# A change to a kernel

A Trainium2 kernel in Tile. Each change is traced through the code before it is run; then its result is given, and at the end why.

## The inputs

From the reference program:

~~~python
D_MODEL = 1024
BATCH = 1
SEQ = 1024
DEPTH = 1
DEC_BATCH = 8
DEC_SEQ = 8
PAST_LEN = 8192
PAGE_SIZE = 128
N_MIXERS = 4
G = D_MODEL // N_MIXERS
N_BLOCKS = 10
D_IN = N_BLOCKS * G
SC_WIDTH = 3
POOL_WINDOWS = (2, 4, 8, 16)
N_POOL = len(POOL_WINDOWS)
POOL_CH = G // N_POOL
POOL_BUF = max(POOL_WINDOWS) - 1
HGRN_HEADS = 4
HGRN_DK = G // HGRN_HEADS
HGRN_DV = G // HGRN_HEADS
HGRN_CHUNK = 64
CONF_WIDTH = 31
D_FF = -(-8 * D_MODEL // (3 * 256)) * 256
EPS = 1e-6
F_MIN = 1e-20
kernel_name = 'hybrid_shortconv_pool_hgrn2_conformer_step'
_drawn_inputs = setup_inputs
def setup_inputs(seed: int = 0) -> dict:
    key = jax.random.key(seed)
    ks = jax.random.split(key, 32)
    def nrm(k, shape, s):
        return jax.random.normal(k, shape, jnp.float32) * s
    def gain(k, shape):
        return 1.0 + 0.05 * jax.random.normal(k, shape, jnp.float32)
    return {
        'x_prompt': nrm(ks[0], (BATCH, SEQ, D_MODEL), 1.0),
        'x_sample': nrm(ks[1], (DEC_BATCH, DEC_SEQ, D_MODEL), 1.0),
        'state_conv': nrm(ks[2], (DEC_BATCH, DEPTH, SC_WIDTH - 1, G), 1.0),
        'state_pool': nrm(ks[3], (DEC_BATCH, DEPTH, POOL_BUF, G), 1.0),
        'state_hgrn': nrm(ks[4], (DEC_BATCH, DEPTH, HGRN_HEADS, HGRN_DK, HGRN_DV), 0.5),
        'state_conf': nrm(ks[5], (DEC_BATCH, DEPTH, CONF_WIDTH - 1, G), 0.5),
        'norm_mix_pre': gain(ks[6], (DEPTH, D_MODEL)),
        'norm_mix_post': gain(ks[7], (DEPTH, D_MODEL)),
        'w_in': nrm(ks[8], (DEPTH, D_MODEL, D_IN), D_MODEL ** -0.5),
        'conv_w': nrm(ks[9], (DEPTH, SC_WIDTH, G), SC_WIDTH ** -0.5),
        'pool_w': nrm(ks[10], (DEPTH, N_POOL, POOL_CH, POOL_CH), POOL_CH ** -0.5),
        'pool_scale': gain(ks[11], (DEPTH, G)),
        'hgrn_lb': nrm(ks[12], (DEPTH, G), 0.5),
        'hgrn_norm': gain(ks[13], (DEPTH, G)),
        'conf_dw': nrm(ks[14], (DEPTH, CONF_WIDTH, G), CONF_WIDTH ** -0.5),
        'conf_b': nrm(ks[15], (DEPTH, G), 0.02),
        'conf_ln_g': gain(ks[16], (DEPTH, G)),
        'conf_ln_b': nrm(ks[17], (DEPTH, G), 0.02),
        'w_out': nrm(ks[18], (DEPTH, N_MIXERS * G, D_MODEL), (N_MIXERS * G) ** -0.5),
        'norm_ffn_pre': gain(ks[19], (DEPTH, D_MODEL)),
        'norm_ffn_post': gain(ks[20], (DEPTH, D_MODEL)),
        'w_gate': nrm(ks[21], (DEPTH, D_MODEL, D_FF), D_MODEL ** -0.5),
        'w_up': nrm(ks[22], (DEPTH, D_MODEL, D_FF), D_MODEL ** -0.5),
        'w_down': nrm(ks[23], (DEPTH, D_FF, D_MODEL), D_FF ** -0.5),
    }
def setup_inputs(seed=0):
    import zlib
    import numpy as np
    out = dict(_drawn_inputs(seed))
    spreads = {}
    factors = {'hgrn_norm': 3.449, 'conf_b': 4.77, 'conf_ln_g': 2.777, 'conf_ln_b': 8.0}
    for name, (base, spread) in spreads.items():
        noise = np.random.default_rng([zlib.crc32(name.encode()), seed]).standard_normal(out[name].shape)
        drawn = base * np.exp(spread * noise) if base else spread * noise
        out[name] = __import__('jax').numpy.asarray(drawn.astype(out[name].dtype))
    for name, factor in factors.items():
        out[name] = (out[name] * factor).astype(out[name].dtype)
    return out
~~~

## The kernel

This version passes the check below. Parts that the changes do not touch are left out, as marked.

~~~python
# ... lines 1 to 4 stand in the diff
from concourse import mybir
F32 = mybir.dt.float32
F32R = mybir.dt.float32r
I32 = mybir.dt.int32
U32 = mybir.dt.uint32
AF = mybir.ActivationFunctionType
ALU = mybir.AluOpType
AX = mybir.AxisListType
PSUM = bass.MemoryType.PSUM
P = 128
SEQ = 1024
NB, TB = 8, 8
NT = SEQ + NB * TB
D = 1024
KT = D // P
G = 256
NF = 22
# ... lines 22 to 26 left out
PW = 272
HG = [range(0, 3), range(3, 7), range(7, 11), range(11, 14), range(14, 18), range(18, 22)]
DC = [(0, 448), (448, 384), (832, 256)]
PIECES = (0, 544, 272, 816)
BIG = float(2.0 ** 33)
MAGIC = 0x5F3759DF
_PAR = [("g_mix", 8), ("g_mixpost", 8), ("g_ffn", 8), ("g_ffnpost", 8), ("conv_w", 6), ("pool_scale", 2),
# ... lines 34 to 39 left out
C_ID, C_HO, C_INV, C_SEL, C_IC, C_BM = 0, 128, 130, 132, 134, 166
NCON = 174
def body(ctx, tc, xn, xT, win, wout, wgu, wdn, par, con, msk, poolw, s_conv, s_pool, s_hgrn, s_conf,
         yT, o_conv_p, o_pool_p, o_hgrn_p, o_conf_p, o_conv_s, o_pool_s, o_hgrn_s, o_conf_s, x1d, hd):
    nc = tc.nc
    V, S, PE, GP, SY = nc.vector, nc.scalar, nc.tensor, nc.gpsimd, nc.sync
    cnt = [0]
    def T(pool, shape, tag, dt=F32, bufs=None):
        cnt[0] += 1
        kw = {} if bufs is None else {"bufs": bufs}
        return pool.tile(shape, dt, tag=tag, name=f"{tag}_{cnt[0]}", **kw)
    def TT(out, a, b, op=ALU.mult, eng=None):
        (eng or V).tensor_tensor(out, a, b, op)
    def TS(out, a, s1, s2, op0=ALU.mult, op1=ALU.add, eng=None):
        (eng or V).tensor_scalar(out=out, in0=a, scalar1=s1, scalar2=s2, op0=op0, op1=op1)
    def STT(out, a, s, b, op0=ALU.mult, op1=ALU.add, eng=None):
        (eng or V).scalar_tensor_tensor(out=out, in0=a, scalar=s, in1=b, op0=op0, op1=op1)
    def f32(ap):
        return ap.bitcast(F32)
# ... lines 59 to 66 stand in the diff
    cst = T(const, [P, NCON], "cst")
    SY.dma_start(cst, con)
    ident = cst[:, C_ID:C_ID + P]
    headones = cst[:, C_HO:C_HO + 2]
    def pc(name, i):
        return prm[:, PCOL[name] + i:PCOL[name] + i + 1]
    ones = T(const, [P, P], "ones")
    V.memset(ones, 1.0)
    XH = [T(xp, [P, NT], f"xh{k}", F32R) for k in range(KT)]
    XL = [T(xp, [P, NT], f"xl{k}", F32R) for k in range(KT)]
    def rsqrt_steps(src, shape, scale, tag):
        def t(i, dt=F32):
            return T(const, shape, f"rs_{tag}{i}", dt)
        m, h, y, a = t("m"), t("h"), t("y"), t("a")
        TS(m, src, scale, EPS)
        yield y
        TS(y.bitcast(I32), m.bitcast(I32), -0.5, float(MAGIC))
        TS(h, m, -0.5, 0.0)
        yield y
        for _ in range(3):
            TT(a, y, y)
            yield y
            TT(a, a, h)
            yield y
            STT(y, a, 1.5, y, ALU.add, ALU.mult)
            yield y
    def rsqrt(*args):
        for y in rsqrt_steps(*args):
# ... lines 95 to 101 stand in the diff
        S.copy(hl[:, 0], raw)
        TT(hl[:, 1], raw, f32(hl[:, 0]), ALU.subtract)
    def mm_part(ps, hls, k, c):
        hl, kk, (o, n) = hls[k // 4], k % 4, CH[c]
# ... lines 106 to 118 stand in the diff
        return T(smp, [P, 512], "sm")
    def mm3():
        return [T(mmp, [P, 512], "mm") for _ in CH]
    def ht(n=NT):
        return T(mp, [P, 16 + SEQ + NB * 24], "h", bufs=6)[:, :n]
    def zt(shape=None):
        return T(mp, shape or [P, NT], "z", bufs=2)
    def ut(n):
        return T(mp, [P, n], "u", bufs=2)
    ys = [T(yp, [P, NT], f"y{k}") for k in range(KT)]
    e = T(const, [P, 2], "lbe")
    mx = T(const, [P, 2], "lbm")
    V.tensor_copy(mx, prm[:, PCOL["lb"]:PCOL["lb"] + 2])
    TT(e, prm[:, PCOL["lb"]:PCOL["lb"] + 2], mx, ALU.subtract)
    S.activation(e, e, AF.Exp)
    V.reciprocal(mx, e)
# ... lines 135 to 137 left out
    TT(low, e, e, ALU.subtract)
    TS(oml, low, -1.0, 1.0)
    def tiny_stats(tiles, o, gr, scale, tag, pool, rhs=None, w=1):
        st = T(pool, [P, 512], "sm")
        if gr[-1][1] < P:
            V.memset(st[:, :w * len(gr)], 1.0)
        for i, (go, gn) in enumerate(gr):
            for j, t in enumerate(tiles):
                PE.matmul(st[:gn, i * w:(i + 1) * w], t[:, go - o:go - o + gn], ones[:, :1] if rhs is None else rhs,
                          start=j == 0, stop=j == len(tiles) - 1, skip_group_check=True)
        return rsqrt(st[:, :w * len(gr)], [P, w * len(gr)], scale, tag)
    def bcast(ps, col, n, off=0):
        PE.matmul(ps[:, off:off + n], col[:n].to_broadcast([n, P]), ident[:n, :n], start=True, stop=True,
                  skip_group_check=True)
    def groups_in(o, n):
        return [(go, gn) for go, gn in GRP if o <= go < o + n]
    wraw, wq = {}, {}
    def load_unit(n):
        wraw[n] = [load_w(win[n][:, h * 4:h * 4 + 4]) for h in range(2)]
    def prep_unit(n):
        if n not in wraw:
# ... lines 159 to 165 stand in the diff
    for c, (o, n) in enumerate(CH):
        for i, (go, gn) in enumerate(GRP):
            if o <= go < o + n:
                SY.dma_start(xs[i][:gn], xn[go:go + gn, :])
        if c != 1:
            load_unit(18 if c == 0 else 16)
    sst = [T(const, [P, 4], f"ss{c}") for c in range(3)]
    V.memset(sst[2], 1.0)
    def x_idx(c):
        o, n = CH[c]
        return [i for i, (go, gn) in enumerate(GRP) if o <= go < o + n]
    def x_sq(c):
        ss = sst[c]
        for a, i in enumerate(x_idx(c)):
            gn = GRP[i][1]
            junk = ht(D)
            S.activation(junk[:gn], xs[i][:gn], AF.Square, accum_out=ss[:gn, a:a + 1])
            yield ss
    def x_norm(c, ss):
        idx = x_idx(c)
        for r in rsqrt_steps(ss[:, :len(idx)], [P, len(idx)], 1.0 / D, f"x{CH[c][1]}"):
            yield
        for a, i in enumerate(idx):
            gn = GRP[i][1]
            TS(xs[i][:gn], xs[i][:gn], r[:gn, a:a + 1], 0.0, eng=GP if c and a % 2 else V)
            yield
    def x_split(c, k):
        o, n = CH[c]
        ps = T(mmp, [P, 512], "mm") if k % 2 and c < 2 else sm()
        for i in x_idx(c):
            go, gn = GRP[i]
            PE.transpose(ps[:, go - o:go - o + gn], xs[i][:gn, k * P:(k + 1) * P], ident[:gn, :gn])
        S.activation(XH[k][:, o:o + n], ps[:, :n], AF.Copy, scale=pc("g_mix", k))
        STT(XL[k][:, o:o + n], ps[:, :n], pc("g_mix", k), f32(XH[k][:, o:o + n]), ALU.mult, ALU.subtract)
    with tc.manual_schedule(engines={mybir.EngineType.Activation, mybir.EngineType.DVE, mybir.EngineType.PE}):
        sq = [x_sq(c) for c in range(3)]
        def steps(g, n):
            for _ in range(n):
                next(g, None)
        for ss in sq[0]:
            pass
        steps(x_norm(0, ss), 99)
        prep_unit(18)
        next(sq[1])
        ss1 = next(sq[1])
# ... lines 211 to 254 left out
    def token_stats(tiles, groups, scale, tag, rhs=None, w=1):
# ... lines 256 to 271 left out
    def evac(ps, out, func=AF.Copy):
# ... lines 273 to 313 left out
    def d_fin():
        sq = [ht(), ht()]
# ... lines 316 to 365 left out
    BW = 16 + SEQ + NB * 24
    def b_p(j, ps):
# ... lines 368 to 381 left out
        steps = 2 if j == 0 else 4
        tiles = [ht(BW) for _ in range(2)]
        for i in range(steps):
            nxt = tiles[i % 2]
            lo = 2 * sh - 1
# ... lines 387 to 428 left out
    def hgrn(j):
        f, q, v = HF[j], HQ[j], HV[j]
        S.activation(f, f, AF.Identity, scale=oml[:, j:j + 1], bias=low[:, j:j + 1])
        kk = ht()
        S.activation(kk, f, AF.Identity, scale=-1.0, bias=ones[:, :1])
# ... lines 434 to 452 left out
        for h in range(2):
            hs = slice(64 * h, 64 * h + 64)
            for hf in range(2):
                ps = sm()
                for g in range(4):
                    o = (hf * 4 + g) * P
                    PE.matmul(ps[:, g * P:(g + 1) * P], kb[hs, o:o + P], qa[hs, o:o + P], start=True, stop=True,
                              skip_group_check=True)
# ... lines 461 to 465 left out
        for h in range(2):
            hs = slice(64 * h, 64 * h + 64)
# ... lines 468 to 470 left out
        t2 = ht(NT // 2).rearrange("p (b r) -> p b r", r=2)
# ... lines 472 to 485 left out
        for b in (4, 8, 16, 32, 64):
# ... lines 487 to 491 left out
            for h in range(2):
                hs = slice(64 * h, 64 * h + 64)
                ps = sm()
                for g in range(NG):
# ... lines 496 to 498 left out
                    PE.matmul(ps[:rows, g * 64:(g + 1) * 64], kk[hs, g * P:g * P + rows], rhs, start=True, stop=True,
                              skip_group_check=True)
# ... lines 501 to 510 left out
            if b == 4:
                for h in range(2):
                    hs = slice(64 * h, 64 * h + 64)
# ... lines 514 to 528 left out
        for g in range(9):
# ... lines 530 to 532 left out
            kt = T(mp, [P, P], "khat", bufs=2)
# ... lines 534 to 541 left out
            for h in range(2):
                hs = slice(64 * h, 64 * h + 64)
                PE.matmul(op[hs, :gn], v[:gn, g, hs], attn[:gn, h, go:go + gn], start=g == 0, stop=True,
                          skip_group_check=True)
            S.copy(o_sb[:, go:go + gn], op[:, :gn])
            S.activation(sqo[:, go:go + gn], op[:, :gn], AF.Square)
            if g < 8:
# ... lines 549 to 551 left out
                for h in range(2):
                    hs = slice(64 * h, 64 * h + 64)
# ... lines 554 to 557 left out
                if g == 7:
                    for h in range(2):
                        hs = slice(64 * h, 64 * h + 64)
                        SY.dma_start(o_hgrn_p[j][hs], nx[hs, hs])
                yield 0.4
            else:
                vx = zt([64, 2, 8, 64])
                for h in range(2):
                    for b in range(NB):
                        S.activation(vx[:, h, b], v[:64, 8, 64 * h:64 * h + 64], AF.Copy,
                                     scale=cst[:64, C_BM + b:C_BM + b + 1])
                up = sm()
                for h in range(2):
                    hs = slice(64 * h, 64 * h + 64)
                    PE.matmul(up[hs, :], kt[:64, hs], vx[:, h].rearrange("p b d -> p (b d)"), start=True, stop=True,
                              skip_group_check=True)
                sn = ht(512).rearrange("p (b d) -> p b d", d=64)
                for h in range(2):
                    hs = slice(64 * h, 64 * h + 64)
                    TT(sn[hs], s0[hs, :, hs], tots[8][hs, SEQ // 8:].unsqueeze(2).to_broadcast([64, 8, 64]))
                TT(sn, sn, up.rearrange("p (b d) -> p b d", d=64), ALU.add)
                SY.dma_start(o_hgrn_s[j], sn)
                yield 1.8
        r = token_stats([sqo], GRP, 1.0 / 64, "hd", rhs=headones, w=2)
        rx = zt([P, 18, 64])
        S.copy(rx, r.unsqueeze(2).to_broadcast([P, 18, 64]))
        rx = rx.rearrange("p (g h) d -> p g (h d)", h=2)
        yield 1.5
        for c, (o, n) in enumerate(CH):
            ps = sm()
            for i, (go, gn) in enumerate(GRP):
                if o <= go < o + n:
                    PE.matmul(ps[:, go - o:go - o + gn], rx[:gn, i], ident[:gn, :gn],
                              start=True, stop=True, skip_group_check=True)
            STT(ys[4 + j][:, o:o + n], o_sb[:, o:o + n], pc("hnorm", j), ps[:, :n], ALU.mult, ALU.mult)
            yield 0.5
    def c_g(j, ps):
        z = zt()
        evac(ps, z, AF.Silu)
        for c, (o, n) in enumerate(CH):
            TT(ys[4 + j][:, o:o + n], ys[4 + j][:, o:o + n], z[:, o:o + n])
    bg = []
    def b_start(j, ps):
        for _ in b_p(j, ps):
            pass
    def pump(budget):
        while bg and budget > 0:
            try:
                budget -= next(bg[0])
            except StopIteration:
                bg.pop(0)
    units = [(18, lambda ps: d_gate(0, ps), None), (16, lambda ps: d_val(0, ps), lambda: d_conv(0)),
             (10, lambda ps: c_f(0, ps), None), (12, lambda ps: c_v(0, ps), None),
             (8, lambda ps: c_q(0, ps), lambda: hgrn(0)),
             (19, lambda ps: d_gate(1, ps), None), (17, lambda ps: d_val(1, ps), None),
             (4, lambda ps: a_u(0, ps), None), (2, lambda ps: a_c(0, ps), None), (0, lambda ps: a_b(0, ps), None),
             (6, lambda ps: b_start(0, ps), None), (7, lambda ps: b_start(1, ps), None),
             (11, lambda ps: c_f(1, ps), None), (13, lambda ps: c_v(1, ps), None),
# ... lines 616 to 621 stand in the diff
            bg.append(d_conv(1))
        if n == 14:
            bg.append(d_fin())
            pump(1e9)
        if n in pu:
            ps = pu[n]
# ... lines 628 to 685 stand in the diff
    X2 = {}
# ... lines 687 to 813 stand in the diff
                for wi, xi in ((0, 0), (0, 1), (1, 0)):
                    PE.matmul(ps[:, :PW], wop[:, wi, kk * P:(kk + 1) * P], x(kk, xi),
                              start=first and kk == 0 and wi == 0 and xi == 0, stop=kk == 3 and wi == 1,
                              skip_group_check=True)
        def buf(tag):
            return T(w3, [P, PW], tag, bufs=2)
        a11, s2, s1, a12, s3, a22, s4 = hid[i]
        prod(a, a11, "b11", True)
        p1 = buf("p1")
        S.copy(p1, a[:, :PW])
        yield
        prod(b, s2, "t2", True)
        u2 = buf("u2")
        TT(u2, b[:, :PW], p1, ALU.add)
        yield
        prod(c, s1, "t1", True)
        yield
        prod(a, a12, "b21", False)
        g0 = buf("g0")
        S.activation(g0, a[:, :PW], AF.Silu)
        yield
        prod(b, s3, "t3", False)
        u3, c22 = buf("u3"), buf("c22")
        TT(u3, b[:, :PW], p1, ALU.add)
        TT(c22, c[:, :PW], u3, ALU.add)
        yield
        prod(b, a22, "t4", False)
        TT(p1, b[:, :PW], p1, ALU.add)
        yield
        prod(c, s4, "b22", False)
        TT(u2, c[:, :PW], u2, ALU.add)
        S.activation(u2, u2, AF.Silu)
        oa, ob = PIECES[2 * pr], PIECES[2 * pr + 1]
        TT(hst[:, 0], g0, p1)
        TT(hst[:, 1], u2, c22)
        SY.dma_start(hd[i][:, oa:oa + PW], hst[:, 0])
        SY.dma_start(hd[i][:, ob:ob + PW], hst[:, 1])
        yield
# ... lines 852 to 881 stand in the diff
            raw = raw2k()[:, :n]
            SY.dma_start(raw, hd[k][:, o:o + n])
            S.copy(hl[0][:, o:o + n], raw)
            TT(hl[1][:, o:o + n], raw, f32(hl[0][:, o:o + n]), ALU.subtract)
        hops[k] = hl
# ... lines 887 to 893 stand in the diff
    def down(ps, g, wd, c, more=False, first=True):
        o, n = DC[c]
        for kk, k in enumerate(HG[g]):
            for wi, xi in ((0, 0), (0, 1), (1, 0)):
                PE.matmul(ps[:, :n], wd[:, wi, kk * P:(kk + 1) * P], hops[k][xi][:, o:o + n],
                          start=first and kk == 0 and wi == 0 and xi == 0,
                          stop=not more and k == HG[g][-1] and wi == 1)
    for k in HG[0]:
        load_h(k)
    wds = {(0, j): load_wd(0, j) for j in range(2)}
# ... lines 904 to 911 stand in the diff
        if j % 2 and j // 2 < len(HG[g + 1]):
# ... lines 913 to 919 stand in the diff
            if g == 0:
                S.copy(acc[j][:, o:o + n], ps[c][:, :n])
            else:
# ... lines 923 to 935 stand in the diff
        for j in range(KT):
            y = acc[j][:, o:o + n]
            STT(y, y, pc("g_ffnpost", j), rb[:, :n], ALU.mult, ALU.mult)
            TT(y, y, x1t[j // 2][:, j % 2], ALU.add, eng=GP if c and j % 2 else V)
            SY.dma_start(yT[j * P:(j + 1) * P, o:o + n], y)
            yield
    with tc.manual_schedule(engines={mybir.EngineType.Activation, mybir.EngineType.DVE, mybir.EngineType.PE}):
        fin = iter(())
        steps = [(c, j) for c in range(len(DC)) for j in range(KT)]
# ... lines 945 to 953 stand in the diff
        for i, (c, j) in enumerate(steps):
            o, n = DC[c]
            ahead(i + 2)
# ... lines 957 to 964 stand in the diff
            down(ps, NL, wds[c, NL, j], c, more=True)
            down(ps, NL + 1, wds[NL + 1, j], c, first=False)
            y = acc[j][:, o:o + n]
            TT(y, ps[:, :n], y, ALU.add)
            if j == 1:
                sqa = sq
            elif j:
                TT(sqa, sqa, sq, ALU.add)
            sq = T(hp, [P, 448], "sq", bufs=3)[:, :n]
            S.activation(sq, y, AF.Square)
            for _ in range((11, 1, 1, 1, 2, 1, 2, 1)[j]):
                next(fin, None)
            if j == KT - 1:
                TT(sqa, sqa, sq, ALU.add)
                prev, fin = fin, finish(c, sqa, x1[c])
                if c == len(DC) - 1:
                    next(fin)
                for _ in prev:
                    pass
        for _ in fin:
            pass
def _constants():
# ... lines 987 to 999 left out
    for b in (4, 8, 16):
        full = (s // (2 * b) == t // (2 * b)) & (s % (2 * b) < b)
        m.append(full[:, (np.arange(P) % (2 * b)) >= b])
    return con, np.concatenate(m, axis=1).astype(np.uint32)
_OUTS = [("yT", (D, NT)), ("conv_p", (2, P, 2)), ("pool_p", (2, P, 15)), ("hgrn_p", (2, P, 64)),
         ("conf_p", (2, P, 30)), ("conv_s", (2, P, 8, 2)), ("pool_s", (2, P, 8, 15)), ("hgrn_s", (2, P, 8, 64)),
         ("conf_s", (2, P, 8, 30)), ("x1", (D, NT)), ("hd", (NF, P, NT))]
def kernel(**inputs):
    import concourse.bacc as bacc
    from concourse.bass_utils import run_bass_kernel_spmd as run
# ... lines 1010 to 1015 left out
    def state(s):
# ... lines 1017 to 1028 left out
    hst = np.zeros((2, P, NB, P), np.float32)
# ... lines 1030 to 1039 left out
    args = [nc.dram_tensor(k, v.shape, mybir.dt.from_np(v.dtype), kind="ExternalInput").ap() for k, v in ins.items()]
    args += [nc.dram_tensor(k, s, F32, kind="ExternalOutput").ap() for k, s in _OUTS]
# ... lines 1042 to 1052 left out
~~~

## The check

Each version is built for the chip and then run in the instruction-level simulator with its race detector on. The run must end, and the outputs must be finite and agree with the reference within bounds. A version can fail by a data race, a semaphore race, a deadlock, NaN or inf, wrong values, a read of memory that it has not written, or a refusal by the build. The simulator fills memory that was never written with NaN and refuses most reads of bytes that still belong to an earlier tile. Tile gives a tile its slot at its first write; tiles of one tag take their slots in the order in which the code first writes them, while other ready work may be reordered; a deadlock over slots is found when the kernel is built. The race detector takes semaphore waits and drains, with what follows from them, as order. Queue order serves between TensorE's matmuls and transposes, except in the row-tile case below; on another engine it does not order a compute instruction's write after an earlier compute instruction's read, whatever the distance. It also counts as data races, when nothing orders them, two engines on one PSUM bank and 32-partition quadrant, reads included; two matmuls from different row tiles of one tiling mode into one bank and quadrant; and two Pool instructions in which different Q7 cores both read or both write the same 16 partitions, the cores being counted from each operand's start partition. A wait on an engine's compute instruction covers its earlier compute instructions. Most reads of SBUF or PSUM bytes last written under another tensor's name are refused, padding included.

## Change 1, to the kernel above

~~~diff
--- before.py
+++ after.py
@@ -1,4 +1,5 @@
 from contextlib import ExitStack
+from itertools import islice
 import numpy as np
 import concourse.bass as bass
 import concourse.tile as tile
@@ -59,8 +60,8 @@
     ph1, ph12 = ExitStack(), ExitStack()
     const = ctx.enter_context(tc.tile_pool(name="const", bufs=1, side="right"))
     xp = ctx.enter_context(tc.tile_pool(name="xp", bufs=1, side="right"))
+    wp = ctx.enter_context(tc.tile_pool(name="wp", bufs=4, reuse_waits="tile"))
     mp = ph1.enter_context(tc.tile_pool(name="mp", bufs=1))
-    wp = ph1.enter_context(tc.tile_pool(name="wp", bufs=4))
     yp = ph1.enter_context(tc.tile_pool(name="yp", bufs=1))
     prm = T(const, [P, NPAR], "prm")
     SY.dma_start(prm, par)
@@ -95,7 +96,7 @@
             pass
         return y
     def load_w(src, kt=4):
-        raw = T(wp, [P, kt, P], "raw")
+        raw = T(wp, [P, 4 * P], "raw").rearrange("p (k c) -> p k c", c=P)
         SY.dma_start(raw, src)
         return raw
     def split_w(raw, hl):
@@ -106,13 +107,12 @@
         for wi, X in ((0, XH), (0, XL), (1, XH)):
             PE.matmul(ps[c][:, :n], hl[:, wi, kk], X[k][:, o:o + n], start=k == 0 and wi == 0 and X is XH,
                       stop=k == KT - 1 and wi == 1)
-    def mm_unit(ps, hls):
-        for k in range(KT):
+    def mm_unit(ps, hls, korder):
+        for k in korder:
             hl, kk = hls[k // 4], k % 4
             for wi, X in ((0, XH), (0, XL), (1, XH)):
                 for c, (o, n) in enumerate(CH):
-                    PE.matmul(ps[c][:, :n], hl[:, wi, kk], X[k][:, o:o + n], start=k == 0 and wi == 0 and X is XH,
-                              stop=k == KT - 1 and wi == 1)
+                    PE.matmul(ps[c][:, :n], hl[:, wi, kk], X[k][:, o:o + n], start=k == korder[0] and wi == 0 and X is XH, stop=k == korder[-1] and wi == 1)
     mmp = ph12.enter_context(tc.tile_pool(name="mm", bufs=6, space=PSUM))
     smp = ph12.enter_context(tc.tile_pool(name="sm", bufs=2, space=PSUM))
     def sm():
@@ -159,7 +159,7 @@
             load_unit(n)
         wq[n] = []
         for raw in wraw.pop(n):
-            hl = T(wp, [P, 2, 4, P], "whl", F32R)
+            hl = T(wp, [P, 2, 4 * P], "wop", F32R).rearrange("p w (k c) -> p w k c", c=P)
             split_w(raw, hl)
             wq[n].append(hl)
     xs = [ys[i][:, :D] for i in range(KT)] + [ht(D)]
@@ -616,6 +616,7 @@
              (9, lambda ps: c_q(1, ps), lambda: hgrn(1)),
              (5, lambda ps: a_u(1, ps), None), (3, lambda ps: a_c(1, ps), None), (1, lambda ps: a_b(1, ps), None),
              (14, lambda ps: c_g(0, ps), None), (15, lambda ps: c_g(1, ps), None)]
+    korder = (6, 7, 2, 3, 0, 1, 4, 5)
     for n, handler, work in units:
         if n == 6:
             pump(1e9)
@@ -628,58 +629,62 @@
         else:
             prep_unit(n)
             ps = mm3()
-            mm_unit(ps, wq.pop(n))
+            mm_unit(ps, wq.pop(n), korder if n == 15 else range(KT))
         handler(ps)
         if work is not None:
             bg.insert(0, work())
         pump(11.0)
     pump(1e9)
-    korder = (6, 7, 2, 3, 0, 1, 4, 5)
-    for o in PIECES:
-        for k in korder:
-            S.copy(XH[k][:, o:o + PW], ys[k][:, o:o + PW])
-            TT(XL[k][:, o:o + PW], ys[k][:, o:o + PW], f32(XH[k][:, o:o + PW]), ALU.subtract)
+    turns = {"wop": 0, "raw": 0}
+    def wop(pools):
+        pool, bufs = pools[turns["wop"] % len(pools)]
+        turns["wop"] += len(pools) > 1
+        return T(pool, [P, 2, 4 * P], "wop", F32R, bufs=bufs)
+    def raw2k():
+        pool, bufs = rawp[turns["raw"] % len(rawp)]
+        turns["raw"] += 1
+        return T(pool, [P, 4 * P], "raw", bufs=bufs)
+    def split2k(raw, hl):
+        S.copy(hl[:, 0], raw)
+        TT(hl[:, 1], raw, f32(hl[:, 0]), ALU.subtract)
+    WO = []
+    def prep_out(pools):
+        n = len(WO)
+        hl = [wop(pools) for h in range(2)]
+        for h in range(2):
+            raw = raw2k()
+            SY.dma_start(raw.rearrange("p (k c) -> p k c", c=P), wout[n][:, h * 4:h * 4 + 4])
+            split2k(raw, hl[h])
+        WO.append(hl)
+    rawp = [(wp, 4)]
+    for n in range(2):
+        prep_out([(wp, 4)])
+    for k in korder:
+        for o, n in ([(0, NT)] if k != korder[-1] else [(o, PW) for o in PIECES]):
+            S.copy(XH[k][:, o:o + n], ys[k][:, o:o + n])
+            TT(XL[k][:, o:o + n], ys[k][:, o:o + n], f32(XH[k][:, o:o + n]), ALU.subtract)
     ph1.close()
     ph12.close()
     psp = ctx.enter_context(tc.tile_pool(name="psp", bufs=8, space=PSUM, reuse_waits="tile"))
     def bank():
         return T(psp, [P, 512], "p")
-    ph23, phx2, phm, phw = ExitStack(), ExitStack(), ExitStack(), ExitStack()
-    tpa = ph23.enter_context(tc.tile_pool(name="tpa", bufs=1, side="right", reuse_waits="tile"))
-    px = phx2.enter_context(tc.tile_pool(name="px", bufs=4, side="right", reuse_waits="tile"))
+    phm, phw, ph3a = (ExitStack() for _ in range(3))
+    px = ctx.enter_context(tc.tile_pool(name="px", bufs=9, side="right", reuse_waits="tile"))
     pm = phm.enter_context(tc.tile_pool(name="pm", bufs=1, side="right", reuse_waits="tile"))
     wqa = ctx.enter_context(tc.tile_pool(name="wqa", bufs=1, reuse_waits="tile"))
     wqb = phw.enter_context(tc.tile_pool(name="wqb", bufs=1, reuse_waits="tile"))
-    rawp = [(wqa, 4)]
-    def wop(pool=None):
-        return T(pool, [P, 2, 4 * P], "wb", F32R, bufs=6 if pool is wqb else 3) if pool else T(wqa, [P, 2, 4 * P], "wop", F32R, bufs=10)
-    def raw2k(turn=[0]):
-        pool, n = rawp[turn[0] % len(rawp)]
-        turn[0] += 1
-        return T(pool, [P, 4 * P], "raw", bufs=n)
-    def split2k(raw, hl):
-        S.copy(hl[:, 0], raw)
-        TT(hl[:, 1], raw, f32(hl[:, 0]), ALU.subtract)
-    WO = []
-    for n in range(KT):
-        hl = [wop(wqb if n < 3 else None) for h in range(2)]
-        for h in range(2):
-            raw = raw2k()
-            SY.dma_start(raw.rearrange("p (k c) -> p k c", c=P), wout[n][:, h * 4:h * 4 + 4])
-            split2k(raw, hl[h])
-        WO.append(hl)
-    def rstd_rows(sq, n, tag):
-        gr = [(a, min(P, n - a)) for a in range(0, n, P)]
+    WOPS = [(wqa, 6)] * 2 + [(wp, 4)] * 4 + [(wqa, 6)] * 4
+    LAG = 2
+    def stats(sq, n):
+        gr = [min(a, n - P) for a in range(0, n, P)]
         st = bank()
-        if n % P:
-            V.memset(st[:, :len(gr)], 1.0)
-        for i, (a, w) in enumerate(gr):
-            PE.matmul(st[:w, i:i + 1], sq[:, a:a + w], ones[:, :1], start=True, stop=True, skip_group_check=True)
-        return rsqrt(st[:, :len(gr)], [P, len(gr)], 1.0 / D, tag), gr
-    def spread(r, gr, lo=0):
+        for i, a in enumerate(gr):
+            PE.matmul(st[:, i:i + 1], sq[:, a:a + P], ones[:, :1], start=True, stop=True, skip_group_check=True)
+        return st[:, :len(gr)], gr
+    def spread(r, gr):
         ps = bank()
-        for i, (a, w) in enumerate(gr):
-            bcast(ps, r[:, i:i + 1], w, a - lo)
+        for i, a in enumerate(gr):
+            bcast(ps, r[:, i:i + 1], P, a)
         return ps
     def wide(ap):
         return ap.unsqueeze(1).to_broadcast([P, 4, PW])
@@ -687,127 +692,294 @@
     xTk = xT.rearrange("(k p) t -> p k t", p=P)
     x1k = x1d.rearrange("(k p) t -> p k t", p=P)
     HALF = (slice(0, 4), slice(4, 8))
-    def squares(items):
-        for i, t in enumerate(items):
-            if i == 0:
-                acc = T(pm, [P, PW], "sqa", bufs=2)
-                S.activation(acc, t, AF.Square)
-            else:
-                sq = T(pm, [P, PW], "sq", bufs=2)
-                S.activation(sq, t, AF.Square)
-                TT(acc, acc, sq, ALU.add)
-            yield acc
+    MM = 0.1135
+    due = []
     def project(q):
         o = PIECES[q]
-        m = [None, None]
-        sqs = None
-        for i, nt in enumerate((0, 1, 2, 3, 4, 5, 6, 7) if q < 3 else (3, 4, 5, 6, 7, 0, 1, 2)):
-            h = nt // 4
-            if m[h] is None:
-                m[h] = T(pm, [P, 4, PW], "m", bufs=3)
-            ps = bank()
-            for ki, k in enumerate(korder):
-                for wi, X in ((0, XH), (0, XL), (1, XH)):
-                    kk = (k % 4) * P
-                    PE.matmul(ps[:, :PW], WO[nt][k // 4][:, wi, kk:kk + P], X[k][:, o:o + PW],
-                              start=ki == 0 and wi == 0 and X is XH, stop=ki == KT - 1 and wi == 1)
-            S.activation(m[h][:, nt % 4], ps[:, :PW], AF.Copy, scale=pc("g_mixpost", nt))
-            if i == 0:
-                acc = T(pm, [P, PW], "sqa", bufs=2)
-                S.activation(acc, ps[:, :PW], AF.Square)
-            else:
-                sq = T(pm, [P, PW], "sq", bufs=2)
-                S.activation(sq, ps[:, :PW], AF.Square)
-                TT(acc, acc, sq, ALU.add)
-            yield m, acc
-    def residual(q, m, acc):
+        m, acc = M[q], A[q]
+        group = 3 if q == 0 else 1
+        order = (5, 6, 7, 0, 1, 2, 3, 4) if q == 3 else range(KT)
+        for n0 in range(0, KT, group):
+            nts = [order[i] for i in range(n0, min(n0 + group, KT))]
+            ps = {nt: bank() for nt in nts}
+            for part in ((korder[:-1], korder[-1:]) if group > 1 else (korder[:4], korder[4:])):
+                for nt in nts:
+                    while len(WO) < min(nt + 3, KT):
+                        prep_out([(wqa if len(WO) < 5 else wqb, 6)])
+                    for k in part:
+                        for wi, X in ((0, XH), (0, XL), (1, XH)):
+                            kk = (k % 4) * P
+                            PE.matmul(ps[nt][:, :PW], WO[nt][k // 4][:, wi, kk:kk + P], X[k][:, o:o + PW],
+                                      start=k == korder[0] and wi == 0 and X is XH, stop=k == korder[-1] and wi == 1)
+                    if part[-1] == korder[-1]:
+                        if nt // 4 not in m:
+                            m[nt // 4] = T(pm, [P, 4, PW], "m", bufs=3)
+                        S.activation(m[nt // 4][:, nt % 4], ps[nt][:, :PW], AF.Copy, scale=pc("g_mixpost", nt))
+                        sq = T(pm, [P, PW], "sq" if acc else "sqa", bufs=2)
+                        S.activation(sq, ps[nt][:, :PW], AF.Square)
+                        if acc:
+                            due.append((0.36, lambda sq=sq: TT(acc[0], acc[0], sq, ALU.add)))
+                        else:
+                            acc.append(sq)
+                    yield len(part) * 3
+    def norm(sq, n, tag):
+        st, gr = stats(sq, n)
+        yield None
+        for r in rsqrt_steps(st, [P, len(gr)], 1.0 / D, tag):
+            yield -0.2
+        for _ in range(LAG):
+            yield None
+        rb = spread(r, gr)
+        yield None
+        return rb
+    def residual(q):
         o = PIECES[q]
+        m = M[q]
         x = [T(px, [P, 4, PW], "x") for _ in range(2)]
         for h in range(2):
             SY.dma_start(x[h], xTk[:, HALF[h], o:o + PW])
-        r = rstd_rows(acc, PW, "p2")
-        yield
-        rb = spread(*r)
+        yield None
+        rb = yield from norm(A[q][0], PW, f"a{q % 2}")
+        sqs = []
         for h in range(2):
             TT(m[h], m[h], wide(rb[:, :PW]))
+            yield 1.2
             TT(x[h], m[h], x[h], ALU.add)
             SY.dma_start(x1k[:, HALF[h], o:o + PW], x[h])
-        for acc in squares([x[k // 4][:, k % 4] for k in range(KT)]):
-            pass
-        yield
-        r = rstd_rows(acc, PW, "p2")
-        yield
-        rb = spread(*r)
-        for k in range(KT):
-            xk = x[k // 4][:, k % 4]
-            STT(xk, xk, pc("g_ffn", k), rb[:, :PW], ALU.mult, ALU.mult)
-            if q % 2 == 0 or k >= 4:
+            yield 1.2
+            for sq in sqs[1:]:
+                TT(sqs[0], sqs[0], sq, ALU.add)
+                yield 0.36
+            new = [T(pm, [P, PW], "rq", bufs=3) if h or k else T(pm, [P, PW], "rqa", bufs=1) for k in range(3)]
+            for k, sq in enumerate(new):
+                S.activation(sq, x[h][:, k], AF.Square)
+            sqs = sqs[:1] + new
+            if not h:
+                sqs.append(T(pm, [P, PW], "rq", bufs=3))
+                S.activation(sqs[-1], x[h][:, 3], AF.Square)
+        for i in range(3):
+            TT(sqs[0], sqs[0], sqs[1 + i], ALU.add)
+            yield 0.36
+            if i == 0:
+                sqs.append(T(pm, [P, PW], "rq", bufs=3))
+                S.activation(sqs[-1], x[1][:, 3], AF.Square)
+        TT(sqs[0], sqs[0], sqs[4], ALU.add)
+        yield 0.36
+        for _ in range(LAG):
+            yield None
+        rb = yield from norm(sqs[0], PW, f"b{q % 2}")
+        for k in range(KT + 2):
+            if k < KT:
+                xk = x[k // 4][:, k % 4]
+                STT(xk, xk, pc("g_ffn", k), rb[:, :PW], ALU.mult, ALU.mult)
                 S.copy(XH[k][:, o:o + PW], xk)
-                TT(XL[k][:, o:o + PW], xk, f32(XH[k][:, o:o + PW]), ALU.subtract)
+                yield 0.42
+            if k >= 2:
+                xk = x[(k - 2) // 4][:, (k - 2) % 4]
+                TT(XL[k - 2][:, o:o + PW], xk, f32(XH[k - 2][:, o:o + PW]), ALU.subtract)
+                yield 0.36
         X2[q] = x
-        yield
     TOP = {}
-    def combos(pr, pool):
-        (b11, b21), (b12, b22) = X2.pop(2 * pr), X2.pop(2 * pr + 1)
+    T1 = {}
+    def combos(pr):
+        while not (2 * pr in X2 and 2 * pr + 1 in X2):
+            yield None
+        tiles = X2.pop(2 * pr) + X2.pop(2 * pr + 1)
+        b11, b21, b12, b22 = tiles
+        T1[pr] = b11
+        TT(b11, b12, b11, ALU.subtract)
+        yield 1.2
+        TT(b12, b22, b12, ALU.subtract)
+        yield 1.2
+        TT(b22, b22, b11, ALU.subtract)
+        yield 1.2
+        TT(b21, b21, b22, ALU.subtract)
+        yield 1.2
+        TT_[pr] = tiles
+    TT_ = {}
+    def split_t(pr):
+        tiles = TT_[pr]
+        for name, t in (("t2", tiles[3]), ("t3", tiles[2]), ("t4", tiles[1])):
+            hi = T(tpp, [P, 4, PW], f"{name}_{pr}", F32R)
+            S.copy(hi, t)
+            lo = T(px, [P, 4, PW], "x", F32R)
+            TT(lo, t, f32(hi), ALU.subtract)
+            TOP[name, pr] = hi, lo
+            yield 1.2
+    def put_t1(pr):
         o = PIECES[2 * pr + 1]
-        TT(b11, b12, b11, ALU.subtract)
-        TT(b12, b22, b12, ALU.subtract)
-        TT(b22, b22, b11, ALU.subtract)
-        TT(b21, b21, b22, ALU.subtract)
         for k in range(4):
-            S.copy(XH[k][:, o:o + PW], b11[:, k])
-            TT(XL[k][:, o:o + PW], b11[:, k], f32(XH[k][:, o:o + PW]), ALU.subtract)
-        for name, t in (("t2", b22), ("t3", b12), ("t4", b21)):
-            hl = T(pool, [P, 2, 4, PW], f"{name}_{pr}", F32R)
-            S.copy(hl[:, 0], t)
-            TT(hl[:, 1], t, f32(hl[:, 0]), ALU.subtract)
-            TOP[name, pr] = hl
-    def prep_hidden(i, spare=None):
-        a11, a12, a21, a22 = blk = [raw2k() for _ in range(4)]
+            S.copy(XH[k][:, o:o + PW], T1[pr][:, k])
+            TT(XL[k][:, o:o + PW], T1[pr][:, k], f32(XH[k][:, o:o + PW]), ALU.subtract)
+            yield 0.36
+    def load_hidden(i):
+        blk = [raw2k() for _ in range(4)]
         for b in range(4):
             SY.dma_start(blk[b], wgu[i][:, b])
-        h11, h12, h22, hs1, hs2, hs3, hs4 = (wop() for _ in range(7))
+        return blk
+    def prep_plain(i, pool, raws=None):
+        if raws is None:
+            raws = load_hidden(i)
+            for _ in range(4):
+                yield None
+        hid[i] = [wop([pool]) for _ in range(4)]
+        for raw, hl in zip(raws, hid[i]):
+            split2k(raw, hl)
+            yield 0.6
+    def prep_hidden(i, gate=None):
+        a11, a12, a21, a22 = load_hidden(i)
+        h11 = wop(WOPS)
         split2k(a11, h11)
-        s3 = T(pm, [P, 4, PW], "m", bufs=3)[:, 0:2].rearrange("p a b -> p (a b)")[:, :4 * P] if spare else raw2k()
+        yield 0.6
+        s3 = T(pm, [P, 4 * P], "m", bufs=3) if gate else raw2k()
         TT(s3, a11, a21, ALU.subtract)
+        yield 0.6
         TT(a21, a21, a22, ALU.add)
+        yield 0.6
         TT(a11, a21, a11, ALU.subtract)
+        yield 0.6
+        hs2 = wop(WOPS)
         split2k(a11, hs2)
+        yield 0.6
+        hs1 = wop(WOPS)
         split2k(a21, hs1)
+        yield 0.6
+        h12 = wop(WOPS)
         split2k(a12, h12)
+        yield 0.6
         TT(a12, a12, a11, ALU.subtract)
+        yield 0.6
+        hs3 = wop(WOPS)
         split2k(s3, hs3)
+        yield 0.6
+        h22 = wop(WOPS)
         split2k(a22, h22)
+        yield 0.6
+        while gate and gate[0]:
+            yield None
+        hs4 = wop(WOPS)
         split2k(a12, hs4)
-        return h11, hs2, hs1, h12, hs3, h22, hs4
-    prev, hid = None, {}
-    for q in range(4):
-        pj = project(q)
-        for i in range(KT):
-            got = next(pj)
-            if prev is not None and i in (0, 1, 3, 4):
-                next(prev)
-            if i == 6 and q == 2:
-                combos(0, tpa)
-            if i == 3 and q == 3:
-                hid[0] = prep_hidden(0, True)
-        prev = residual(q, *got)
-    for _ in prev:
-        pass
+        hid[i] = h11, hs2, hs1, h12, hs3, h22, hs4
+    def chain(*gens):
+        for g in gens:
+            yield from g
+    def run(gen):
+        for _ in gen:
+            pass
+    hid = {}
+    NPL = 3
+    M, A = [{} for _ in range(4)], [[] for _ in range(4)]
+    def plain(i, *pieces):
+        for q in pieces:
+            o = PIECES[q]
+            ps = [bank(), bank()]
+            for r in range(2):
+                for k in range(KT):
+                    w = hid[i][2 * r + k // 4]
+                    for wi, X in ((0, XH), (0, XL), (1, XH)):
+                        PE.matmul(ps[r][:, :PW], w[:, wi, (k % 4) * P:(k % 4 + 1) * P], X[k][:, o:o + PW],
+                                  start=k == 0 and wi == 0 and X is XH, stop=k == KT - 1 and wi == 1)
+                    if k == 3:
+                        yield 12
+                if r == 0:
+                    g0 = T(pm, [P, PW], "sq", bufs=2)
+                    S.activation(g0, ps[0][:, :PW], AF.Silu)
+                else:
+                    def post(ps=ps[1], g0=g0, o=o):
+                        hst = T(pm, [P, PW], "sqa", bufs=2)
+                        TT(hst, ps[:, :PW], g0)
+                        SY.dma_start(hd[i][:, o:o + PW], hst)
+                    due.append((0.36, post))
+                yield 12
+    crit, bulk = [], []
+    state = {"carry": 0.0, "tiny": 0}
+    def fill(work, blocked):
+        for g in list(work):
+            if g not in blocked:
+                try:
+                    cost = next(g)
+                except StopIteration:
+                    work.remove(g)
+                    continue
+                if cost is not None:
+                    return cost
+                blocked.append(g)
+        return None
+    def drive(products):
+        for n in products:
+            budget = n * MM + state["carry"]
+            for cost, fn in due:
+                fn()
+                budget -= cost
+            due.clear()
+            blocked = []
+            while budget > 0:
+                cost = fill(crit, blocked)
+                if cost is None:
+                    cost = fill(bulk, blocked)
+                    if cost is None:
+                        break
+                elif cost < 0:
+                    state["tiny"] += 1
+                    if state["tiny"] % 3 == 0:
+                        cost -= fill(bulk, blocked) or 0.0
+                budget -= abs(cost)
+            state["carry"] = min(budget, 0.0)
+    pe_order = tc.manual_schedule(engines={mybir.EngineType.PE, mybir.EngineType.DVE})
+    pe_order.__enter__()
+    res = [residual(q) for q in range(4)]
+    for q in range(3):
+        drive(project(q))
+        crit.insert(0, res[q])
+    raws = load_hidden(0)
+    pj = project(3)
+    drive(islice(pj, 6))
+    prep = [prep_plain(0, (wqb, 6), raws), prep_plain(1, (wp, 4)), prep_plain(2, (wqa, 6))]
+    drive(islice(pj, 4))
+    for _ in range(6):
+        next(prep[0], None)
+        state["carry"] -= 0.6
+        drive(islice(pj, 1))
+    crit[:] = [chain(*prep)] + res
+    bulk.append(combos(0))
+    for i in range(NPL):
+        run(prep[i])
+        for q in range(2):
+            run(res[q])
+            drive(plain(i, q))
+    run(res[2])
+    drive(chain(plain(0, 2), plain(1, 2)))
+    run(chain(*crit))
+    del crit[:]
+    bulk.append(combos(1))
+    drive(plain(0, 3))
+    run(chain(*bulk))
+    del bulk[:]
+    phw.close()
+    tpp = ctx.enter_context(tc.tile_pool(name="tpp", bufs=1, reuse_waits="tile"))
+    gate = [True]
+    bulk += [split_t(0), put_t1(0), split_t(1)]
+    drive(chain(plain(2, 2), plain(1, 3)))
+    bulk.insert(1, prep_hidden(NPL, gate))
+    drive(plain(2, 3))
+    gate[0] = False
+    bulk.append(put_t1(1))
+    run(chain(*bulk))
+    for cost, fn in due:
+        fn()
+    due.clear()
+    pe_order.__exit__(None, None, None)
     phm.close()
-    phw.close()
-    ph3a = ExitStack()
-    tpb = ph3a.enter_context(tc.tile_pool(name="tpb", bufs=1, reuse_waits="tile"))
     w3 = ph3a.enter_context(tc.tile_pool(name="w3", bufs=1, reuse_waits="tile"))
     def xop(name, pr):
         if name in ("t2", "t3", "t4"):
-            return lambda kk, w: TOP[name, pr][:, w, kk]
+            return lambda kk, w: TOP[name, pr][w][:, kk]
         off, half = {"b11": (0, 0), "b21": (4, 0), "b22": (4, 1), "t1": (0, 1)}[name]
         o = PIECES[2 * pr + half]
         return lambda kk, w: (XH, XL)[w][off + kk][:, o:o + PW]
     def strassen(i, pr):
         a, b, c = bank(), bank(), bank()
-        hst = T(w3, [P, 2, PW], "hst", bufs=3)
+        hst = T(w3, [P, 2, PW], "hst", bufs=2)
         def prod(ps, wop, name, first):
             x = xop(name, pr)
             for kk in range(4):
@@ -852,30 +1024,20 @@
     def together(*gens):
         for _ in zip(*gens):
             pass
-    together(strassen(0, 0))
-    combos(1, tpb)
-    phx2.close()
-    rawp.append((ph3a.enter_context(tc.tile_pool(name="w4", bufs=1, reuse_waits="tile")), 6))
-    hid[1] = prep_hidden(1)
-    together(strassen(1, 0))
-    together(strassen(0, 1))
-    together(strassen(1, 1))
-    for i in range(2, NF - 2):
-        hid[i] = prep_hidden(i)
-        together(strassen(i, 0), strassen(i, 1))
-    for i in (NF - 2, NF - 1):
-        hid[i] = prep_hidden(i)
+    phw.close()
+    rawp.append((ph3a.enter_context(tc.tile_pool(name="w4", bufs=1, reuse_waits="tile")), 4))
+    for i in range(NPL, NF):
+        if i > NPL:
+            run(prep_hidden(i))
+        if i < NF - 1:
+            together(strassen(i, 0), strassen(i, 1))
     for pr in range(2):
-        for i in (NF - 2, NF - 1):
-            together(strassen(i, pr))
-        if pr == 0:
-            ph23.close()
-            hpa = ctx.enter_context(tc.tile_pool(name="hpa", bufs=1, side="right", reuse_waits="tile"))
+        together(strassen(NF - 1, pr))
     hops = {}
     def load_h(k):
         i = k % 11
         if i < 3:
-            hl = [T(hpa, [P, NT], f"h{w}{i}", F32R) for w in range(2)]
+            hl = [T(px, [P, 4, PW], "x", F32R).rearrange("p a b -> p (a b)") for w in range(2)]
         else:
             hl = [T(xp, [P, NT], f"x{'hl'[w]}{i - 3}", F32R) for w in range(2)]
         for o, n in DC:
@@ -887,7 +1049,7 @@
     def load_wd(g, j, pool=None):
         ks = HG[g]
         raw = raw2k()[:, :len(ks) * P]
-        hl = wop(pool)[:, :, :len(ks) * P]
+        hl = wop([pool] if pool else WOPS)[:, :, :len(ks) * P]
         SY.dma_start(raw.rearrange("p (k c) -> p k c", c=P), wdn[j][:, ks[0]:ks[-1] + 1])
         split2k(raw, hl)
         return hl
@@ -904,8 +1066,9 @@
     rawp.pop()
     ph3a.close()
     hp = ctx.enter_context(tc.tile_pool(name="hp", bufs=1, reuse_waits="tile"))
-    rawp.append((hp, 4))
-    acc = [T(hp, [P, NT], f"acc{j}") for j in range(KT)]
+    rawp.append((hp, 3))
+    acc = [T(tpp, [P, 4, PW], f"t{j % 3 + 2}_{j // 3}").rearrange("p a b -> p (a b)") for j in range(6)]
+    acc += [T(hp, [P, NT], f"acc{j}") for j in (6, 7)]
     NL = len(HG) - 2
     steps = [(g, j) for g in range(NL) for j in range(KT)] + [(NL, 0), (NL + 1, 0)]
     for i, (g, j) in enumerate(steps[:-2]):
@@ -913,7 +1076,7 @@
             load_h(HG[g + 1][j // 2])
         if g == NL - 1 and j % 2 == 0:
             load_h(HG[NL + 1][j // 2])
-        wds[steps[i + 2]] = load_wd(*steps[i + 2])
+        wds[steps[i + 2]] = load_wd(*steps[i + 2], pool=(wp, 4) if steps[i + 2][0] > NL else None)
         ps = [bank() for _ in DC]
         for c, (o, n) in enumerate(DC):
             down(ps[c], g, wds[g, j], c)
@@ -923,13 +1086,8 @@
                 TT(acc[j][:, o:o + n], ps[c][:, :n], acc[j][:, o:o + n], ALU.add)
     def finish(c, sqa, x1t):
         o, n = DC[c]
-        gr = [(a, min(P, n - a)) for a in range(0, n, P)]
-        st = bank()
-        if n % P:
-            V.memset(st[:, :len(gr)], 1.0)
-        for i, (a, w) in enumerate(gr):
-            PE.matmul(st[:w, i:i + 1], sqa[:, a:a + w], ones[:, :1], start=True, stop=True, skip_group_check=True)
-        for r in rsqrt_steps(st[:, :len(gr)], [P, len(gr)], 1.0 / D, f"f{c}"):
+        st, gr = stats(sqa, n)
+        for r in rsqrt_steps(st, [P, len(gr)], 1.0 / D, f"f{c}"):
             yield
         rb = spread(r, gr)
         yield
@@ -945,9 +1103,9 @@
         def ahead(i):
             if 0 < i < len(steps):
                 c, j = steps[i]
-                wds[c, NL, j] = load_wd(NL, j, hp)
+                wds[c, NL, j] = load_wd(NL, j, (hp, 1) if i % 3 == 1 else (wqa, 6))
                 if c == 0:
-                    wds[NL + 1, j] = load_wd(NL + 1, j)
+                    wds[NL + 1, j] = load_wd(NL + 1, j, (wp, 4) if j < 4 else (wqa, 6))
         wds[0, NL, 0] = wds[NL, 0]
         ahead(1)
         x1 = {}
@@ -957,8 +1115,8 @@
             if j == 0:
                 x1[c] = []
                 for m in range(KT // 2):
-                    s = (c * 4 + m) % 6
-                    t = T(hpa, [P, NT], f"h{s % 2}{s // 2}")[:, :2 * n].rearrange("p (k t) -> p k t", k=2)
+                    t = T(px, [P, 4, PW], "x").rearrange("p a b -> p (a b)")[:, :2 * n]
+                    t = t.rearrange("p (k t) -> p k t", k=2)
                     SY.dma_start(t, x1k[:, 2 * m:2 * m + 2, o:o + n])
                     x1[c].append(t)
             ps = bank()
~~~

### Trace

1. Inventory, in diff order.
- `islice` is imported. `wp` moves to `ctx`, below `mp` and `yp`. `load_w` and `prep_unit` flatten their tiles, and tag `whl` becomes `wop`.
- `mm_unit` takes `korder`, and unit 15 uses it.
- `wop`/`raw2k`/`prep_out` rotate over pools. The first two WO blocks go to `wp`, and XH/XL are copied by k.
- `px` has 9 slots. `wqa` has 6 `wop`, `wqb` 6, and `stats`/`spread` use overlapping 128-token groups.
- `project`, `residual`, `combos`, `split_t`, `put_t1`, `plain`, `drive` are driven by budgets under manual PE and DVE order.
- Hidden blocks 0..2 are plain products and 3..21 Strassen. `tpp` replaces `tpa` and `tpb`.
- `load_h` and x1 use `px`. `acc` uses `tpp` plus `hp`, and the last phase has new `wop` pools.

2. `mm_unit` with korder (6,7,2,3,0,1,4,5): start holds at k=6, wi 0, XH, and stop at k=5, wi 1. Each bank is opened once by its first matmul. `hls[k // 4]` still selects the proper half. Correct.

3. Do the stats read unwritten PSUM without the memset? For n=272, `min(a, n - P)` gives 0,128,144. Each matmul writes all 128 partitions of its column, so `st[:, :3]` is full. `spread` writes 0..127, 128..255, 144..271, each with start=True. Columns 144..255 are overwritten by the same tokens' values, not added, since first_mm clears the bits and overwrites. For 448 the starts are 0,128,256,320; for 384 and 256 they divide evenly.

4. WO slots: n=0,1 take the 4 `wp` slots, n=2,3,4 the 6 of `wqa`, n=5,6,7 the 6 of `wqb`. Nothing rotates, because `turns["wop"] += len(pools) > 1` adds 0. Piece 3 goes 5,6,7,0,1,2,3,4. `islice(pj, 6)` covers 5,6,7 in two parts each, then hid[0] takes `wqb`. The next 4 steps cover 0 and 1, which frees `wp` for hid[1], and the last 6 cover 2,3,4, which frees `wqa` for hid[2]. 6+4+6=16 equals all the yields, and islice takes none extra.

5. `m` has 3 slots, and piece q+1's second tile needs one of piece q's. Could PE queue behind it? In piece 1 that write stands at step 10. The residual emits its DMA at step 1, stats at 2, eleven rsqrt yields in about 3..5, then lag, spread and the first `TT(m[h], ...)` near 7 or 8. In piece 3 the second m tile comes at step 8, about level with that TT. The waiting instruction is an ACT evacuation, and ACT is not in manual order. It holds one bank of 8, while `spread` needs one more. No DVE or PE instruction before the TT needs that m tile. No cycle.

6. `rqa` has 1 slot and `rq` 3. Residual 3 needs residual 2's stats to release `rqa`. Residual 2 stands before it in `crit` and began a piece earlier. While residual 2 lives, residual 3 moves only on residual 2's None yields, and it needs some eight steps before its own squares. `rq`: three squares in half 0, three adds before half 1's three, one add before the fourth. The tags `a{q % 2}`, `b{q % 2}` repeat two pieces apart, after the earlier spread has been emitted.

7. `px`: 8 x tiles plus 1. In `split_t(0)` the t2 lo takes slot nine, and t3's lo needs another. b22 of pair 0 is free once its copy and subtract are done, and slots come from a free pool, so it goes there. t4's lo takes b12's. T1 stays live until `put_t1(0)`, which needs no new slot. Pair 1 repeats with one slot spare. Under strict rotation, t3's lo would wait for T1, whose release comes later in DVE order; the described allocation takes a free slot instead.

8. Does `put_t1` overwrite normalised x that a plain product still needs? Piece 1 is read by plain(0,1), (1,1), (2,1), all emitted in the loop before `bulk += ...`. Piece 3 is read by plain(0,3), (1,3), (2,3), and `put_t1(1)` is appended after the last. All 12 plain pairs are present. `combos` touches only x tiles, and waits for X2, which is set after the XL splits. Rows 2r and 2r+1 give gate at r=0 and up at r=1, as in Strassen's a11·b11+a12·b21 under Silu.

9. hid[3]: WOPS turns 0..6 are wqa, wqa, four wp, wqa. hid[2] holds 4 of 6 wqa, so two are free. wp is free after plain(1,3), emitted before `bulk.insert(1, ...)`. The seventh is behind `gate`, opened after plain(2,3). s3 comes from `m`, whose tiles are finished. `run(chain(*bulk))` runs with the gate open and cannot spin.

10. Last phase: NL+1's j=0..3 fill `wp`, and j=4..7 hold 4 of `wqa`. Steps i, i+1, i+2 are live together, one of them in `hp` through `i % 3 == 1`. So `wqa` holds 4+2=6. At i=5: persistent four plus steps 5 and 6. At i=7: four plus 8 and 9. At i=22: four plus 23. The single hp slot was last read at step i-1. It fits.

11. `load_h`: k=0..2 take 6 px slots, three of them as lo tiles end. k=11..13 follow g=0's use. x1 takes 4 per chunk, and the third chunk needs chunk 0's, finished during chunk 1. 2·448=896 fits 1088. `acc` tags t2_0..t4_1 match `split_t`'s names, and each is fully written at g=0 before it is added to.

12. Space in bytes per partition, last phase: xp 69632, px 9·4352=39168, wp 24576, wqa 24576, tpp 26112, hp 8704+6144+4096+5376=24320. Sum 208384, against about 212,800 usable: about 4,400 left for `const`. The plain phase is 69632+39168+24576+24576+26112+pm 21760=205824; the w4 phase 207488. The old last phase came to 205568, so growth is 2816 plus 12 small rsqrt tiles (384). Printed const parts: cst about 704, ones 512, rsqrt tiles about 2 KiB, small vectors. `NPAR`, the width of prm, and any mask tile stand in omitted lines, so the total cannot be formed. If the masks are in `mp`, an estimate near 4 KiB fits.

13. Pool order: left wp, wqa, wqb; `phw.close()` precedes tpp, and then ph3a goes on top. Right px, then pm, closed later. Last in first out on each side. The second `phw.close()` is empty.

14. No certain fault appears. The riskiest new access is the lo tile in `px`, closed by the copy and subtract that free b22 before t3's lo. What remains is the const total and opening a pool inside the manual block. The forecast is a pass, with a build refusal over space or a slot deadlock as the alternatives.

Verdict before the run: it passes the check (chance of passing: 74 in 100).

### Result

The version passed the check.

## Why change 1 passed

A near version deadlocked:

~~~text
DeadlockException: Deadlock detected!
Tile rs_p2y_636_4662 (needed by I-4667, InstTensorScalarPtr from kernel.py::55) is waiting for a slot of tag 'rs_p2y' of pool 'const' (bufs=1); all of that tag's slots are held by rs_p2y_610_4559.
Tile raw_648_4712 (needed by I-4716, InstDMACopy from kernel.py::811) is waiting for a slot of tag 'raw' of pool 'wp' (bufs=4); all of that tag's slots are held by raw_631_4615, raw_645_4709, raw_646_4710, raw_647_4711.
If the tiles on a line above must be live at the same time, raise bufs= for their tag or give some of them another tag.
  line 1191, in kernel: with tile.TileContext(nc) as tc, ExitStack() as ctx:
~~~

From that version to this one (the hunks that bear on the fault; 11 others are left out):

~~~diff
--- before.py
+++ after.py
@@ -743,10 +736,9 @@
         o = PIECES[q]
         m = M[q]
-        xr = [T(px, [P, 4, PW], "x", F32R) for _ in range(2)]
-        x = [f32(t) for t in xr]
+        x = [T(px, [P, 4, PW], "x") for _ in range(2)]
         for h in range(2):
             SY.dma_start(x[h], xTk[:, HALF[h], o:o + PW])
         yield None
-        rb = yield from norm(A[q][0], PW, "p2")
+        rb = yield from norm(A[q][0], PW, f"a{q % 2}")
         sqs = []
         for h in range(2):
@@ -756,13 +748,25 @@
             SY.dma_start(x1k[:, HALF[h], o:o + PW], x[h])
             yield 1.2
-            for k in range(4):
-                sqs.append(T(pm, [P, PW], "sq", bufs=4) if sqs else T(pm, [P, PW], "sqa", bufs=2))
-                S.activation(sqs[-1], x[h][:, k], AF.Square)
-            for sq in sqs[1:] if h else ():
+            for sq in sqs[1:]:
                 TT(sqs[0], sqs[0], sq, ALU.add)
                 yield 0.36
+            new = [T(pm, [P, PW], "rq", bufs=3) if h or k else T(pm, [P, PW], "rqa", bufs=1) for k in range(3)]
+            for k, sq in enumerate(new):
+                S.activation(sq, x[h][:, k], AF.Square)
+            sqs = sqs[:1] + new
+            if not h:
+                sqs.append(T(pm, [P, PW], "rq", bufs=3))
+                S.activation(sqs[-1], x[h][:, 3], AF.Square)
+        for i in range(3):
+            TT(sqs[0], sqs[0], sqs[1 + i], ALU.add)
+            yield 0.36
+            if i == 0:
+                sqs.append(T(pm, [P, PW], "rq", bufs=3))
+                S.activation(sqs[-1], x[1][:, 3], AF.Square)
+        TT(sqs[0], sqs[0], sqs[4], ALU.add)
+        yield 0.36
         for _ in range(LAG):
             yield None
-        rb = yield from norm(sqs[0], PW, "p2")
+        rb = yield from norm(sqs[0], PW, f"b{q % 2}")
         for k in range(KT + 2):
             if k < KT:
@@ -811,7 +818,11 @@
             SY.dma_start(blk[b], wgu[i][:, b])
         return blk
-    def prep_plain(i, pool):
+    def prep_plain(i, pool, raws=None):
+        if raws is None:
+            raws = load_hidden(i)
+            for _ in range(4):
+                yield None
         hid[i] = [wop([pool]) for _ in range(4)]
-        for raw, hl in zip(load_hidden(i), hid[i]):
+        for raw, hl in zip(raws, hid[i]):
             split2k(raw, hl)
             yield 0.6
@@ -917,26 +928,30 @@
     pe_order = tc.manual_schedule(engines={mybir.EngineType.PE, mybir.EngineType.DVE})
     pe_order.__enter__()
+    res = [residual(q) for q in range(4)]
     for q in range(3):
         drive(project(q))
-        crit.insert(0, residual(q))
+        crit.insert(0, res[q])
+    raws = load_hidden(0)
     pj = project(3)
     drive(islice(pj, 6))
-    prep = [prep_plain(i, p) for i, p in enumerate(((wqb, 6), (wp, 4), (wqa, 6)))]
-    bulk.append(prep[0])
+    prep = [prep_plain(0, (wqb, 6), raws), prep_plain(1, (wp, 4)), prep_plain(2, (wqa, 6))]
     drive(islice(pj, 4))
-    bulk.append(prep[1])
-    drive(islice(pj, 4))
-    drive(pj)
-    bulk.append(prep[2])
-    crit.insert(0, residual(3))
+    for _ in range(6):
+        next(prep[0], None)
+        state["carry"] -= 0.6
+        drive(islice(pj, 1))
+    crit[:] = [chain(*prep)] + res
     bulk.append(combos(0))
-    wpl = phl.enter_context(tc.tile_pool(name="wpl", bufs=1, reuse_waits="tile", side="right"))
     for i in range(NPL):
         run(prep[i])
-        drive(plain(i, 0))
+        for q in range(2):
+            run(res[q])
+            drive(plain(i, q))
+    run(res[2])
+    drive(chain(plain(0, 2), plain(1, 2)))
     run(chain(*crit))
     del crit[:]
     bulk.append(combos(1))
-    drive(plain(0, 1))
+    drive(plain(0, 3))
     run(chain(*bulk))
     del bulk[:]
~~~

The place most likely to break is the `const` scratch of the two norms. Each tag `rs_{tag}{i}` has one slot. `y` is last read by the PE matmuls against `ident` in `spread(r, gr)`, which `norm` emits only after `LAG` further turns. PE and DVE run in written order. If another residual writes `y` under the same tag inside that gap, its DVE instruction waits for a spread still to come.

The near version used `norm(A[q][0], PW, "p2")` and `norm(sqs[0], PW, "p2")` for every residual, and inserted the newest first. Its message names this: `rs_p2y_636` waits for the slot held by `rs_p2y_610`. The `raw` line is likely the other half: four `wp` raws wait for splits on DVE behind the stalled write, while PE waits for those weights ahead of the spread.

This version names the tags `f"a{q % 2}"` and `f"b{q % 2}"`, so a residual's two norms and its neighbour's never share a slot. `crit[:] = [chain(*prep)] + res` puts older residuals first once piece 3 is projected (before that, `crit.insert(0, res[q])` still puts the newest first), and `raws = load_hidden(0)` comes early. Which edit alone suffices was not run. The kernel before the change also used "p2", but called `rstd_rows` and `spread` one `yield` apart, with a single `prev` residual alive. The rule comes from the code and the message.

On a chip. No chip run of this version is shown, and a pass in the simulator leaves that open.

The trace in hindsight. Step 6 decided it: it saw the tags `a{q % 2}`, `b{q % 2}` and that a reuse must come after the earlier spread. It asserted that for pieces two apart without running residuals 0 and 2 or 1 and 3, and did not say that neighbours overlap inside `LAG`. Step 14 ranked the `px` lo tile riskiest; the near version's message points to the rsqrt scratch instead. Recounted: 16 yields, 12 plain pairs, 208384 bytes, about 4,400 left, and 6 `wqa` slots all hold. Step 5's step counts are estimates from the budgets. Step 12 left the `const` total open because `NPAR` and the mask lines are left out; the pass settles that it fits, and settles the doubts over slot order and the pool opened inside the manual block.

To carry over. When generators are interleaved under a manual PE and DVE order, check every single-slot scratch tag from its write to its last reader on the other engine, and whether another live generator writes the same tag in between.
